# A change to a kernel

A Trainium2 kernel in raw Bass. Each change is traced through the code before it is run; then its result is given, and at the end why.

## The inputs

From the reference program:

~~~python
D_MODEL = 2048
BATCH = 1
SEQ = 256
DEPTH = 2
DEC_BATCH = 8
DEC_SEQ = 8
PAST_LEN = 2048
PAGE_SIZE = 128
W_GLA = 3 * D_MODEL // 8
W_LRU = 3 * D_MODEL // 8
W_RET = D_MODEL - W_GLA - W_LRU
H_GLA = 4
DV_GLA = W_GLA // H_GLA
DK_GLA = DV_GLA // 2
GLA_RANK = 16
GLA_TAU = 16.0
H_LRU = 8
BLK_LRU = W_LRU // H_LRU
LRU_CONV = 4
LRU_C = 8.0
H_RET = 4
DK_RET = W_RET // H_RET
DV_RET = W_RET // H_RET
ROPE_BASE = 10000.0
D_FF = 5632
FFN_CONV = 3
CHUNK = 64
EPS = 1e-6
IN_SIZES = (H_GLA * DK_GLA, H_GLA * DK_GLA, W_GLA, GLA_RANK, W_GLA, W_LRU, W_LRU, W_RET, W_RET, W_RET, W_RET)
N_IN = sum(IN_SIZES)
kernel_name = "hymba_gla_rglru_retention_convffn_step"
~~~

The reference program's inputs, by name, type and shape:

~~~text
x_prompt: float32 [1, 256, 2048]
x_sample: float32 [8, 8, 2048]
state_gla: float32 [2, 8, 4, 96, 192]
state_ret: float32 [2, 8, 4, 128, 128]
state_lru: float32 [2, 8, 768]
state_lru_conv: float32 [2, 8, 3, 768]
state_ffn_conv: float32 [2, 8, 2, 11264]
c_prompt: float32 [1, 2048]
c_sample: float32 [8, 2048]
norm1_g: float32 [2, 2048]
norm2_g: float32 [2, 2048]
final_g: float32 [2048]
w_ada: float32 [2, 2048, 12288]
b_ada: float32 [2, 12288]
w_in: float32 [2, 2048, 5904]
gla_w_alpha: float32 [2, 16, 384]
gla_b_alpha: float32 [2, 384]
gla_norm_g: float32 [2, 768]
lru_conv_w: float32 [2, 4, 768]
lru_conv_b: float32 [2, 768]
lru_w_a: float32 [2, 8, 96, 96]
lru_b_a: float32 [2, 768]
lru_w_x: float32 [2, 8, 96, 96]
lru_b_x: float32 [2, 768]
lru_lambda: float32 [2, 768]
ret_norm_g: float32 [2, 512]
w_out: float32 [2, 2048, 2048]
ffn_w_up: float32 [2, 2048, 11264]
ffn_conv_w: float32 [2, 3, 11264]
ffn_conv_b: float32 [2, 11264]
ffn_w_down: float32 [2, 5632, 2048]
~~~

## The kernel

This version passes the check below. Parts that the changes do not touch are left out, as marked.

~~~python
import concourse.bass as bass
from concourse import mybir
from concourse.alu_op_type import AluOpType as ALU
from contextlib import ExitStack
from dataclasses import dataclass
import math
D = 2048
DEPTH = 2
SEQ = 256
NS, TS = 8, 8
T = SEQ + NS * TS
W3 = 768
WR = 512
H = 4
DK, DV = 96, 192
DR = 128
RANK = 16
D_FF = 5632
P = 128
KC = D // P
NB_FF = 2 * D_FF // P
GB = NB_FF // 8
EPS = 1e-6
QSCALE = DK ** -0.5
SP = slice(0, SEQ)
SS = slice(SEQ, T)
PARTS = (8, 8, 6)
FULL = ((0, 128), (128, 128))
LOOK = 4
LAG = 2
AHEAD = 2
ADA_COLS = 1024
SUPERS = 6 * D // ADA_COLS
FIRST = (0, 2)
KT, KVS, RKT_AT = range(39, 72, 10), range(41, 72, 10), range(109, 119, 3)
BEHIND_KT, AMID_KVS, BEHIND_RKT = 0.25, 0.5, 0.25
LATE = (6, 7, 8, 9)
C_N1, C_N2, C_BADA = 0, 16, 32
C_GN, C_CW, C_CB, C_BA, C_BX, C_LAM, C_RN, C_FG, C_AL = 128, 134, 158, 164, 170, 176, 182, 186, 202
C_FF = 256
SH1, SC1, GA1, SH2, SC2 = (16 * i for i in range(5))
LEVELS = (64, 32, 16, 8, 4, 2, 1, 0)
def ga2(l):
    return 80 + 16 * l
def mod_at(l, s):
    return ga2(l) + 8 * (s - 10) if s >= 10 else 8 * s
def gla_segments(h):
    if h % 2 == 0:
        return [(h // 2 * 3, 0, 128, 0), (h // 2 * 3 + 1, 0, 64, 128)]
    return [(h // 2 * 3 + 1, 64, 64, 0), (h // 2 * 3 + 2, 0, 128, 64)]
# ... lines 51 to 66 left out
    def w_in(kind, i, col, width=256, widths=FULL):
        return Panel(kind, l, i, "w_in", l * D, KC, 0, "H", col, width, widths)
    def blocks(block, col, n):
        return [w_in("z", block + 2 * i, col + 256 * i) for i in range(n)]
    def out(part, q, k0, nk):
        return Panel(part, l, q, "w_out", l * D + 128 * k0, nk, k0, "M", 256 * q)
    def low_half(p):
        return Panel(p.kind + "a", l, p.i, p.mat, p.row, KC // 2, 0, p.act, p.col, p.width, p.widths)
    def high_half(p):
        return Panel(p.kind, l, p.i, p.mat, p.row + D // 2, KC // 2, KC // 2, p.act, p.col, p.width, p.widths)
# ... lines 77 to 94 left out
def hole(w):
    if w in KT:
        return BEHIND_KT
    if w in KVS:
        return AMID_KVS
    return BEHIND_RKT if w in RKT_AT else 0
def visits(l):
    heads = [33 + 10 * h + k for h in range(H) for k in (0, 2, 4, 6, 8)]
    if l == 0:
        return [15, 17, 19, 21, 23, 25, 27, 28] + heads + [73, 74, 76, 77, 79, 80, 82, 83, 85, 86, 88, 89, 91, 92, 94, 95, 97, 98, 100, 101,
                         103, 104, 106, 107, 109, 111, 112, 113, 115, 116, 117, 118, 119, 121, 122, 123]
    return heads + [73, 75, 77, 84, 92, 96, 98, 100, 109, 112, 115, 121]
def stream():
# ... lines 108 to 110 left out
    for l in range(DEPTH):
        for half, some in enumerate(layer_panels(l)):
# ... lines 113 to 137 left out
            for at, p in enumerate(some):
                if p in (some[0], panels.get(("qk", 0, 0))):
                    order += [(x, u) for u in range(p.nk // 4) for x in some[at:at + 2]]
                elif (p, 0) not in order:
                    order += [(p, u) for u in range(p.nk // 4)]
            later = []
            for _, of, x in beside.pop(-1, []):
                count += 1
                marks.append((len(grans), "A", of, x, count, len(units)))
                units.append(("A", of, x, count))
            for w, (p, u) in enumerate(order):
                while later and later[0][0] <= w - AHEAD:
                    _, a, mark = later.pop(0)
                    marks[mark] += (len(units),)
                    units.append(a)
# ... lines 153 to 156 left out
                for kind, of, x in beside.pop(w, []):
                    if kind == "A":
                        count += 1
                        later.append((w, ("A", of, x, count), len(marks)))
                    marks.append((len(grans) + (hole(w) if kind == "A" and half == 0 else 0), kind, of, x, count))
            for _, a, mark in later:
                marks[mark] += (len(units),)
                units.append(a)
# ... lines 165 to 182 left out
def job_table():
    par = [f"par{i}" for i in range(7)]
    order = [(0, "c")] + [(0, f"x{t}_{k}") for t in range(3) for k in range(4)] + [(0, n) for n in par] + [(0, "ss1")]
    order += [(0, f"first{s}") for s in FIRST]
    for l in range(DEPTH):
        order += [(l, n) for n in mixer_jobs()] + [(l, f"hist{j}") for j in range(3)] + [(l, "ss2")]
        if l + 1 < DEPTH:
            order.append((l + 1, "par0"))
        order += [(l, f"xo{j}") for j in range(6)]
        order += [(l + 1, n) for n in (par[1:] if l + 1 < DEPTH else []) + ["ss1"]]
    order += [(0, f"y{t}_{k}") for k in range(4) for t in range(3)]
    return {name: i for i, name in enumerate(order)}
# ... lines 195 to 212 left out
def build(nc, I, O):
    f32, f32r, u8 = mybir.dt.float32, mybir.dt.float32r, mybir.dt.uint8
    ACT = mybir.ActivationFunctionType
    PANEL, GRAN, UNITS, MARKS = stream()
    JOB = job_table()
    POS = positions(PANEL)
    NG = len(GRAN)
    ctx = ExitStack()
    with ctx:
        base = (nc.sbuf_base + 31) // 32 * 32
        spot = [base]
        def at(name, shape, dt, offset):
            return nc.alloc_sbuf_tensor_at(name, shape, dt, offset=offset)
        def new(name, shape, dt):
            size = math.prod(shape[1:]) * (1 if dt == u8 else 4)
            t = at(name, shape, dt, spot[0])
            spot[0] += (size + 31) // 32 * 32
            return t
        X = new("X", [P, KC, T], f32)
        HH = new("HH", [P, KC, T], f32r)
        HL = new("HL", [P, KC, T], f32r)
        m_at = spot[0]
        MH = new("MH", [P, KC, T], f32r)
        ML = new("ML", [P, KC, T], f32r)
        RAW = new("RAW", [P, 4, 4, 256], f32)
        WHI = new("WHI", [P, 4, 2, 256], f32r)
        WLO = new("WLO", [P, 4, 2, 256], f32r)
        z_at = spot[0]
        Z = new("Z", [P, 48, T], f32)
        CST = new("CST", [P, 244], f32)
        PAR = new("PAR", [P, 608], f32)
        MOD = new("MOD", [P, 112, 9], f32)
        CACT = new("CACT", [P, KC, 32], f32)
        RS = new("RS", [P, T], f32)
        TMP2 = new("TMP2", [P, 2, 64], f32)
        KEEP = new("KEEP", [P, T], f32)
        ROWS = new("ROWS", [P, 256], f32)
        EB = new("EB", [DK, 2, 10], f32)
        C8 = new("C8", [P, 3, 6], f32)
        H0 = new("H0", [P, 6, 8], f32)
        EO = new("EO", [P, 2, DV], f32)
        assert spot[0] <= nc.sbuf_usable_end, (spot[0], nc.sbuf_usable_end)
        IDENT, ONES = CST[:, 0:128], CST[:, 128:129].broadcast_to([P, 128])
        HIND = CST[:, 132:156].rearrange("p (t h) -> p t h", h=4)
        RIND = CST[:, 156:172].rearrange("p (t h) -> p t h", h=4)
        SEL = CST[0:64, 172:176]
        PICK = CST[:, 176:212]
        OWN = CST[:, 212:244]
        BLK = T * 4
        n_at = m_at - 2 * KC * BLK
        l_at = m_at - KC * BLK
        XIN = at("XIN", [P, 3, D], f32, n_at)
        SROWS = at("SROWS", [P, len(FIRST), 256], f32, m_at)
        CIN = at("CIN", [9, D], f32, z_at + 34 * BLK)
        SQ = at("SQ", [P, KC, T], f32, l_at)
        STG = at("STG", [P, 7, 128], f32, z_at + 22 * BLK)
        NT = at("NT", [P, 6, T], f32, z_at + 26 * BLK)
        SL = at("SL", [P, W3], f32, z_at + 28 * BLK)[32:64]
        WAL = at("WAL", [RANK, H * DK], f32, z_at + 32 * BLK)
        VTM = at("VTM", [P, 3, W3], f32, m_at)
        MSK = at("MSK", [P, 8, 192], f32, m_at)
        BC = at("BC", [DK, H, T], f32, m_at + 9216)
        DE = at("DE", [DK, H, T], f32, m_at + 14336)
        QP = at("QP", [DK, 2, T], f32, m_at + 19456)
        KP = at("KP", [DK, 2, T], f32, m_at + 22016)
        LA2 = at("LA2", [DK, H, T], f32, m_at + 19456)
        ATT = at("ATT", [P, 2, T], f32, m_at + 24576)
        ST = at("ST", [DK, 10, DV], f32, m_at + 27136)
        KTM = at("KTM", [P, 3, DK], f32, m_at + 34816)
        KTMM = at("KTMM", [64, 4, DK], f32, m_at + 35968)
        GM = at("GM", [P, 8, 192], u8, m_at + 39040)
        assert 39040 + 1536 <= 2 * KC * BLK
        OSQ = at("OSQ", [P, 6, T], f32, m_at + 9216)
        GLR = at("GLR", [RANK, T], f32, m_at + 9216)
        HR = [at("HRG", [H, 2, T], f32, m_at + 17920), at("HRR", [H, 2, T], f32, z_at + 26 * BLK)]
        GW = [at("GWA", [P, 6, 192], f32, m_at + 28160), at("GWX", [P, 6, 192], f32, m_at + 32768)]
        OLC = at("OLC", [27, W3], f32, z_at + 28 * BLK)
        RVT = [at("RVT0", [P, WR], f32, m_at + 15360), at("RVT1", [P, WR], f32, m_at + 17408),
               at("RVT2", [64, WR], f32, m_at + 35840)]
        XE = at("XE", [P, 6, 347], f32, z_at + 40 * BLK)
        CY = at("CY", [P, 344], f32, z_at + 40 * BLK + 8352)
        LCO = at("LCO", [P, 6, 27], f32, z_at + 26 * BLK)
        AA = at("AA", [P, 6, T], f32, z_at)
        U0 = at("U0", [P, 6, 8], f32, z_at + 7 * BLK + 192)
        LHO = at("LHO", [P, 6, 9], f32, z_at + 7 * BLK + 1056)
        GI = at("GI", [P, 6, T], f32, z_at + 8 * BLK)
        GR = at("GR", [P, 6, T], f32, z_at + 14 * BLK)
        XC = at("XC", [P, 6, T], f32, z_at + 20 * BLK)
        OLH = at("OLH", [9, W3], f32, z_at + 5632)
        ROT = at("ROT", [P, 2, H, T], f32, m_at + 7680)
        RAT = at("RAT", [P, 2, T], f32, z_at + 18 * BLK)
        RKT = at("RKT", [P, 3, DR], f32, z_at + 20 * BLK)
        RKM = at("RKM", [64, 4, DR], f32, z_at + 22 * BLK)
        RQE = at("RQE", [P, 2, T], f32, z_at + 30 * BLK)
        RG = at("RG", [P, H, T], f32, z_at + 8 * BLK)
        COS = at("COS", [P, T], f32, z_at + 44 * BLK)
        SIN = at("SIN", [P, T], f32, z_at + 45 * BLK)
        RD = at("RD", [P, H, 192], f32, n_at + 2560)
        QD = at("QD", [P, H, T], f32, n_at + 5632)
        KD = at("KD", [P, 2, H], f32, n_at + 10752)
        RST = at("RST", [P, H, 10, DR], f32, l_at)
        STF = at("STF", [P, 1408], f32, z_at)
        HIST = at("HIST", [P, NB_FF, 16], f32, z_at + 36 * BLK)
        XO = at("XO", [P, GB, 18, 8], f32, z_at + 41 * BLK)
        EXT = at("EXT", [P, 4, 338], f32, z_at)
        YC = at("YC", [P, 4, 338], f32, z_at + 5 * BLK)
        HF = at("HF", [P, 2, T], f32, z_at + 10 * BLK)
        OUTF = at("OUTF", [P, 1408], f32, z_at + 12 * BLK)
        OUTP = at("OUTP", [16, 1408], f32, z_at + 17 * BLK)
        YO = at("YO", [P, 3, D], f32, m_at)
        PS = ctx.enter_context(nc.psum_tensor("PS", [P, 8, 512], f32))
        def sem(name):
            return ctx.enter_context(nc.semaphore(name))
# ... lines 326 to 358 left out
        decay_ready = sem("decay_ready")
        qk_ready = sem("qk_ready")
        ktm_ready = sem("ktm_ready")
        ktmm_ready = sem("ktmm_ready")
# ... lines 363 to 405 left out
        silu_done = sem("silu_done")
        hid_f32 = sem("hid_f32")
        hid_hi = sem("hid_hi")
        hid_ready = sem("hid_ready")
        xo_rows = sem("xo_rows")
        rows_out = sem("rows_out")
        yn_ready = sem("yn_ready")
        y_rows = sem("y_rows")
        y_out = sem("y_out")
        block = ctx.enter_context(nc.Block())
        def job_value(name, l):
            return JOB[l, name] + 1
        def bank(name, l):
            return PS[:, 4 + JOB[l, name] % 3, :]
        def freed(name, l):
            return bank_free[JOB[l, name] % 3]
        def pair_of(p):
            return PS[:, p.n % 2 * 2:p.n % 2 * 2 + 2]
        def evicted(p):
            return pair_free[p.n % 2], p.n // 2 + 1
        def ffn_pairs():
            first = 0
            for p, n in enumerate(PARTS):
                yield p, n, first
                first += n
        tiles = [(slice(0, 128), 128), (slice(128, 256), 128), (slice(256, 320), 64)]
        def rows2(ap):
            return ap.rearrange("l k n -> (l k) n")
        WEIGHTS = {n: rows2(I[n]) for n in ("w_in", "w_out", "ffn_w_up", "ffn_w_down")}
        w_ada = rows2(I["w_ada"])
        VT = [(t, k) for t in range(3) for k in range(2)]
        @block.sync
        def _(sp):
            for i, (kind, a, b, value) in enumerate(UNITS):
                if i >= 4:
                    was, _, _, freed_at = UNITS[i - 4]
                    if was == "A":
                        sp.wait_ge(ada_used, freed_at)
                    else:
                        sp.wait_ge(split_ready, freed_at)
                if kind == "A":
                    row, col = a * D + P * (b % KC), ADA_COLS * (b // KC)
                    sp.dma_start(RAW[:, i % 4].rearrange("p c n -> p (c n)"),
                                 w_ada[row:row + P, col:col + ADA_COLS]).then_inc(raw_loaded[i % 4], 16)
                else:
                    row = a.row + 512 * b
                    src = WEIGHTS[a.mat][row:row + 512, a.col:a.col + a.width].rearrange("(c p) n -> p c n", p=P)
                    sp.dma_start(RAW[:, i % 4, :, 0:a.width], src).then_inc(raw_loaded[i % 4], 16)
        @block.gpsimd
        def _(pool):
            def hold(s, v):
                pool.wait_ge(s, v)
                pool.sem_inc(credits, 1)
            def params(l):
                def rows(name, tile, r0, n, width=128):
                    src = I[name]
                    if len(src.shape) == 3:
                        src = src.rearrange("l a n -> l (a n)")
                    src = src[l:l + 1, :].rearrange("o (k p) -> (o k) p", p=width)
                    pool.dma_start(STG[r0:r0 + n, tile, 0:width], src).then_inc(params_in, 16)
# ... lines 466 to 482 left out
            def sum_squares(n):
                for i in range(1, 7):
                    pool.wait_ge(sq_ready, 8 * n + i + 1)
                    op = nc.gpsimd.tensor_tensor(SQ[:, 0:2], SQ[:, 0:2], SQ[:, 2 * i:2 * i + 2], ALU.add)
                    if i < 6:
                        nc.gpsimd.drain()
                op.then_inc(sum_ready, 1)
# ... lines 490 to 498 left out
            for l in range(DEPTH):
# ... lines 500 to 502 left out
                pool.dma_start(SL[24:32], I["state_lru"][l]).then_inc(sl_in, 16)
                def by_head(ap, h):
                    return ap[l, :, h, :, :].rearrange("b d v -> d b v")
                def gla_load(h):
                    pool.dma_start(ST[:, 0:NS, :], by_head(I["state_gla"], h)).then_inc(state_in, 16)
# ... lines 508 to 570 left out
        def _(act):
            A = nc.scalar.activation
            made, passed, marks = [0], [0], [0]
            def drain():
                nc.scalar.drain()
            def signal(s, n=1):
                nc.scalar.drain().then_inc(s, n)
            def his_below(end):
                for g in range(made[0], min(end, NG)):
                    p, c, u = GRAN[g]
                    if c % 4 == 0:
                        act.wait_ge(raw_loaded[u % 4], 16 * (u // 4 + 1))
                    if g >= 4:
                        act.wait_ge(split_used, g - 3)
                    A(WHI[:, g % 4], RAW[:, u % 4, c % 4:c % 4 + 2, :], ACT.Copy).then_inc(hi_ready, 1)
                made[0] = max(made[0], min(end, NG))
# ... lines 587 to 614 left out
            def ada_rows(to):
                while marks[0] < len(MARKS) and MARKS[marks[0]][0] <= to:
                    _, kind, _, x, count = MARKS[marks[0]][:5]
                    if kind == "A" and x % KC == KC - 1:
                        act.wait_ge(ada_used, count)
                        A(ROWS[:], PS[:, 7, 0:256], ACT.Copy).then_inc(rows_ready, 1)
                    marks[0] += 1
            def his_to(to):
                for g in range(passed[0], to):
                    ada_rows(g)
                    his_below(g + 1 + LOOK)
                    if GRAN[g][0].end == g + 1:
                        evict(GRAN[g][0])
                passed[0] = max(passed[0], to)
                ada_rows(to)
            def take(name, l, out, cols, rows=slice(0, P), func=ACT.Copy, **kw):
                act.wait_ge(job_done, job_value(name, l))
                src = bank(name, l)[rows, cols[0]:cols[1]]
                if len(out.shape) == 3:
                    src = src.rearrange("p (a b) -> p a b", a=out.shape[1])
                return A(out, src, func, **kw)
            def squares(i):
                A(SQ[:, 2 * i:2 * i + 2], X[:, 2 * i:2 * i + 2], ACT.Square).then_inc(sq_ready, 1)
            def root(value):
                act.wait_ge(ms_ready, value)
                A(RS[:], RS[:], ACT.Sqrt).then_inc(rms_ready, 1)
            def hn_his(l, n, sc, sh, pairs, on):
                for i in pairs:
                    act.wait_ge(hn_f32, 16 * l + 8 * n + i + 1)
                    s = i % 3 * 2
                    for j in range(2):
                        c = 2 * i + j
                        A(NT[:, s + j, SP], NT[:, s + j, SP], ACT.Identity, scale=MOD[:, sc + c, 0:1], bias=MOD[:, sh + c, 0:1])
                    drain()
                    A(HH[:, 2 * i:2 * i + 2], NT[:, s:s + 2], ACT.Copy).then_inc(hn_hi, 1)
                    on(i)
            def hn_all(l, n, sc, sh, first):
                his_below(first + LOOK)
                hn_his(l, n, sc, sh, range(8), lambda i: his_below(first + 2 * i if i >= 3 else 0))
            def gla_decay(l, h, k):
                n = T if LEVELS[k] <= 4 else SEQ
                act.wait_ge(diff_ready, l * 32 + 8 * h + k + (2 if k == 6 else 1))
                A(DE[:, k % 2, 0:n], DE[:, k % 2, 0:n], ACT.Abs)
                drain()
                A(DE[:, k % 2, 0:n], DE[:, k % 2, 0:n], ACT.Exp, scale=-1.0).then_inc(decay_ready, 1)
            def gla(l):
                e = POS[l, "alpha0"]
                his_to(e - LAG)
                act.wait_ge(alpha_in, l + 1)
                A(LA2[:], DE[:], ACT.Abs)
                A(C8[:, 0, :], PAR[:, C_LAM:C_LAM + 6], ACT.Abs)
                his_to(e - LAG + 1)
# ... lines 667 to 676 left out
                for h in range(H):
                    for k in range(1, 7):
                        gla_decay(l, h, k)
                        if k == 5:
                            act.wait_ge(diff_ready, l * 32 + 8 * h + 7)
                            A(DE[:, 2, :], DE[:, 2, :], ACT.Exp)
                            A(DE[:, 3, :], BC[:, h, :], ACT.Exp)
                            A(EB[:, h % 2, 0:2], BC[:, h, 127:256:128], ACT.Exp)
                            A(EB[:, h % 2, 2:10], BC[:, h, 263:320:8], ACT.Exp)
# ... lines 686 to 858 left out
        def _(dve):
            V = nc.vector
            HHf, MHf = HH[:].bitcast(f32), MH[:].bitcast(f32)
            made, passed, marks, turned = [0], [0], [0], [0]
            def drain():
                V.drain()
            def signal(s, n=1):
                V.drain().then_inc(s, n)
            def los_below(end):
                for g in range(made[0], min(end, NG)):
                    _, c, u = GRAN[g]
                    dve.wait_ge(hi_ready, g + 1)
                    V.tensor_tensor(WLO[:, g % 4], RAW[:, u % 4, c % 4:c % 4 + 2, :], WHI[:, g % 4].bitcast(f32),
                                    ALU.subtract).then_inc(split_ready, 1)
                made[0] = max(made[0], min(end, NG))
# ... lines 874 to 889 left out
            def add_half(p):
                low, src = PANEL[p.kind + "a", p.l, p.i], pair_of(p)
                dve.wait_ge(split_used, p.end)
                dve.wait_ge(*evicted(low))
                if p.kind == "qk":
                    z = Z[0:DK, 2 * p.i:2 * p.i + 2, :]
                    V.scalar_tensor_tensor(z, src[0:DK, :, 0:T], QSCALE if p.i < 2 else 1.0, z,
                                           ALU.mult, ALU.add).then_inc(pair_free[p.n % 2], 1)
                else:
                    z = Z[:, p.i:p.i + 2, :]
                    V.tensor_tensor(z, src[:, :, 0:T], z, ALU.add).then_inc(pair_free[p.n % 2], 1)
            def scale_by(sc, c):
                drain()
                V.scalar_tensor_tensor(MOD[:, sc:sc + 8, :], MOD[:, sc:sc + 8, :], 1.0,
                                       PAR[:, c:c + 8].unsqueeze(2).broadcast_to([P, 8, 9]), ALU.add, ALU.mult)
                drain()
            def modulation(l, s, src, done):
                first = mod_at(l, s)
                V.tensor_tensor(MOD[:, first:first + 8, :], src.rearrange("p (m s) -> p m s", s=9),
                                PAR[:, C_BADA + 8 * s:C_BADA + 8 * s + 8].unsqueeze(2).broadcast_to([P, 8, 9]),
                                ALU.add).then_inc(done, 1)
                if s in (2, 3):
                    scale_by(SC1 + 8 * (s - 2), C_N1 + 8 * (s - 2))
                if s in (8, 9):
                    scale_by(SC2 + 8 * (s - 8), C_N2 + 8 * (s - 8))
            def ada_rows(to):
                while marks[0] < len(MARKS) and MARKS[marks[0]][0] <= to:
                    _, kind, l, s = MARKS[marks[0]][:4]
                    if kind == "M":
                        turned[0] += 1
                        dve.wait_ge(mod_done, turned[0])
                        modulation(l, s, PS[:, 7, 256:328], mod_free)
                    marks[0] += 1
# ... lines 923 to 936 left out
            def job_wait(name, l):
                dve.wait_ge(job_done, job_value(name, l))
            def job(name, l):
                los_to(POS[l, name] - LAG)
                job_wait(name, l)
                return bank(name, l)
            def rms(name, l, value):
                job_wait(name, l)
                V.tensor_scalar(RS[:], bank(name, l)[:, 0:T], 1.0 / D, EPS, ALU.mult, ALU.add).then_inc(freed(name, l), 1)
                signal(ms_ready)
                dve.wait_ge(rms_ready, value)
                V.reciprocal(RS[:], RS[:])
                drain()
            def apply_norm(l, n, sc, sh, pairs, on):
                def low(i):
                    dve.wait_ge(hn_hi, l * 16 + 8 * n + i + 1)
                    V.tensor_tensor(HL[:, 2 * i:2 * i + 2], NT[:, i % 3 * 2:i % 3 * 2 + 2], HHf[:, 2 * i:2 * i + 2],
                                    ALU.subtract).then_inc(hn_ready, 2)
# ... lines 955 to 963 left out
                    if i > pairs[0]:
                        low(i - 1)
                    on(i)
                low(pairs[-1])
                drain()
            def norm_all(l, n, sc, sh, first):
                los_below(first + LOOK)
                apply_norm(l, n, sc, sh, range(8), lambda i: los_below(first + 2 * i - 2 if i >= 4 else 0))
            def take_par(i, l):
                c, n, np_ = ((0, 128, P), (128, 74, P), (256, 88, P), (344, 88, P), (432, 88, P), (520, 88, P), (C_AL, 4, DK))[i]
                job_wait(f"par{i}", l)
                V.tensor_copy(PAR[0:np_, c:c + n], bank(f"par{i}", l)[0:np_, 0:n]).then_inc(freed(f"par{i}", l), 1)
            def gla(l):
                for h in range(H):
                    b = job(f"alpha{h}", l)
                    V.tensor_scalar(DE[:, h, :], b[0:DK, 0:T], PAR[0:DK, C_AL + h:C_AL + h + 1], None,
                                    ALU.add).then_inc(freed(f"alpha{h}", l), 1)
                V.tensor_scalar(C8[:, 1, :], PAR[:, C_LAM:C_LAM + 6], -1.0, 0.0, ALU.mult, ALU.max)
                signal(alpha_in)
                los_to(POS[l, "alpha0"] + LAG)
                dve.wait_ge(softp, l + 1)
                V.scalar_tensor_tensor(DE[:], DE[:], 0.0, LA2[:], ALU.min, ALU.subtract)
                V.tensor_tensor(C8[:, 2, :], C8[:, 0, :], C8[:, 1, :], ALU.add)
                drain()
                V.tensor_scalar(DE[:], DE[:], 1.0 / 16.0, None, ALU.mult)
                V.tensor_scalar(C8[:, 2, :], C8[:, 2, :], -8.0, None, ALU.mult)
                drain()
                for h in range(H):
                    V.tensor_tensor_scan(BC[:, h, :], KEEP[0:DK, :], DE[:, h, :], 0.0, ALU.mult, ALU.add)
                    if h % 2:
                        los_to(POS[l, "alpha0"] + LAG + 2 + h)
                for i in range(4):
                    dve.wait_ge(*evicted(PANEL["qk", l, i]))
                drain()
                def diff(h, k):
                    hs, n = LEVELS[k], T if LEVELS[k] <= 4 else SEQ
                    b = BC[:, h, 0:n].rearrange("p (n m) -> p n m", m=2 * hs)
                    V.tensor_tensor(DE[:, k % 2, 0:n].rearrange("p (n m) -> p n m", m=2 * hs), b,
                                    b[:, :, hs - 1:hs].broadcast_to([DK, n // (2 * hs), 2 * hs]),
                                    ALU.subtract).then_inc(diff_ready, 1)
                def to_end(h):
                    for view, m in ((SP, 128), (SS, TS)):
                        b = BC[:, h, view].rearrange("p (n m) -> p n m", m=m)
                        op = V.tensor_tensor(DE[:, 2, view].rearrange("p (n m) -> p n m", m=m),
                                             b[:, :, m - 1:m].broadcast_to([DK, b.shape[1], m]), b, ALU.subtract)
                    op.then_inc(diff_ready, 1)
                def pick(h, k):
                    name, s = f"lev{h}_{k}", h % 2
                    b = job(name, l)
                    drain()
                    dve.sem_inc(picks, 1)
                    op = V.copy_predicated(ATT[:, s, SP].rearrange("p (a t) -> p a t", a=2),
                                           GM[:, k:k + 1, 0:128].broadcast_to([P, 2, 128]),
                                           b[:, SP].rearrange("p (a t) -> p a t", a=2))
                    if LEVELS[k] <= 4:
                        op = V.copy_predicated(ATT[0:64, s, SS], GM[0:64, k, 128:192], b[0:64, SS])
                    op.then_inc(freed(name, l), 1)
# ... lines 1021 to 1035 left out
                def conv_state():
                    b = job("lcv", l)[:, 0:192].rearrange("p (j c) -> p j c", j=6)
                    V.memset(XE[:, :, 0:3], 0.0)
                    V.tensor_copy(xs[:, :, :, 0:3], b[:, :, 0:24].rearrange("p j (b k) -> p j b k", k=3))
                    V.tensor_copy(H0[:], b[:, :, 24:32]).then_inc(freed("lcv", l), 1)
                    drain()
                    dve.wait_ge(xe_ready, l + 1)
                    V.tensor_copy(LCO[:, :, 0:3], XE[:, :, 256:259])
                    V.tensor_copy(LCO[:, :, 3:27].rearrange("p j (b k) -> p j b k", k=3), xs[:, :, :, 8:11])
                    signal(lco_ready)
                def conv(j):
                    w = [PAR[:, C_CW + 6 * k + j:C_CW + 6 * k + j + 1] for k in range(4)]
                    V.tensor_scalar(CY[:], XE[:, j, 0:344], w[0], PAR[:, C_CB + j:C_CB + j + 1], ALU.mult, ALU.add)
                    drain()
                    for k in (1, 2):
                        V.scalar_tensor_tensor(CY[:], XE[:, j, k:k + 344], w[k], CY[:], ALU.mult, ALU.add)
                        drain()
                    V.scalar_tensor_tensor(XC[:, j, SP], XE[:, j, 3:259], w[3], CY[:, SP], ALU.mult, ALU.add)
                    V.scalar_tensor_tensor(XC[:, j, SS].rearrange("p (b k) -> p b k", k=TS), xs[:, j, :, 3:11], w[3],
                                           CY[:, 256:344].rearrange("p (b k) -> p b k", k=11)[:, :, 3:11], ALU.mult, ALU.add)
                    drain()
                dve.wait_ge(masks_ready, l + 1)
                diff(0, 0)
                for h in range(H):
                    V.memset(ATT[:, h % 2, :], 0.0)
                    for k in range(7):
                        n = T if LEVELS[k] <= 4 else SEQ
                        if k == 1:
                            drain()
                        if k < 6:
                            diff(h, k + 1)
                        if k == 4:
                            to_end(h)
                        dve.wait_ge(decay_ready, l * 32 + 8 * h + k + (2 if k == 6 else 1))
                        V.tensor_tensor(QP[:, k % 2, 0:n], Z[0:DK, h, 0:n], DE[:, k % 2, 0:n], ALU.mult).then_inc(qk_ready, 1)
                        V.tensor_tensor(KP[:, k % 2, 0:n], Z[0:DK, 4 + h, 0:n], DE[:, k % 2, 0:n], ALU.mult).then_inc(qk_ready, 1)
                        if k == 6 and h + 1 < H:
                            drain()
                            diff(h + 1, 0)
                        if k:
                            pick(h, k - 1)
                        elif h:
                            new_state(h - 1)
                        if h >= 2 and k in (1, 3, 5):
                            conv(3 * (h - 2) + k // 2)
                    if h == 3:
                        signal(xc_ready)
                    V.tensor_tensor(KP[:, 1, :], Z[0:DK, 4 + h, :], DE[:, 2, :], ALU.mult).then_inc(qk_ready, 1)
                    V.tensor_tensor(QP[:, 1, :], Z[0:DK, h, :], DE[:, 3, :], ALU.mult).then_inc(qk_ready, 1)
                    pick(h, 6)
                    pick(h, 7)
                    signal(att_ready)
                    if h == 1:
                        conv_state()
                    los_to(POS[l, f"kt{h}"] - LAG)
                    dve.wait_ge(ktm_ready, l * 8 + h + 1)
                    V.tensor_tensor(KTMM[:], KTM[0:64, 2:3, :].broadcast_to([64, 4, DK]),
                                    SEL.unsqueeze(2).broadcast_to([64, 4, DK]), ALU.mult).then_inc(ktmm_ready, 1)
                    dve.wait_ge(state_in, l * 64 + 16 * (h + 1))
                new_state(H - 1)
            def head_sums(n, name, l, width):
                b = job(name, l)
                V.tensor_scalar(HR[n][:, 1, :], b[0:H, 0:T], 1.0 / width, EPS, ALU.mult, ALU.add).then_inc(freed(name, l), 1)
                signal(hms_ready)
            def head_root(n, l):
                dve.wait_ge(hrms_ready, l * 2 + n + 1)
                V.reciprocal(HR[n][:, 0, :], HR[n][:, 1, :]).then_inc(hrs_ready, 1)
            def head_scale(l, bcs, c, z0, gate, count, gates):
                for j in range(count):
                    name = f"{bcs}{j}"
                    b = job(name, l)
                    V.scalar_tensor_tensor(Z[:, z0 + j, :], b[:, 0:T], PAR[:, c + j:c + j + 1],
                                           Z[:, z0 + j, :], ALU.mult, ALU.mult).then_inc(freed(name, l), 1)
                drain()
                dve.wait_ge(gates_ready, gates)
                V.tensor_tensor(Z[:, z0:z0 + count, :], Z[:, z0:z0 + count, :], Z[:, gate:gate + count, :], ALU.mult).then_inc(mix_f32, 1)
# ... lines 1112 to 1251 left out
            V.memset(CACT[:], 0.0).then_inc(cond_zero, 1)
            for t, (tok, n) in enumerate(tiles):
                for k in range(4):
                    job_wait(f"x{t}_{k}", 0)
                    V.tensor_copy(X[:, 4 * k:4 * k + 4, tok],
                                  bank(f"x{t}_{k}", 0).rearrange("p (j t) -> p j t", j=4)[:, :, 0:n]).then_inc(freed(f"x{t}_{k}", 0), 1)
            signal(x_first)
# ... lines 1259 to 1291 left out
        def _(pe):
            passed, marks, turned = [0], [0], [0]
            def mm(out, w, x, start, stop):
                return nc.tensor.matmul(out, w, x, start=start, stop=stop)
            def more(out, w, x):
                return nc.tensor.matmul(out, w, x, start=False, stop=True, skip_group_check=True)
            def begin(name, l):
                i = JOB[l, name]
                if i >= 3:
                    pe.wait_ge(freed(name, l), i // 3)
                return bank(name, l)
            def turn(name, l, pieces, row=0):
                begin(name, l)
                pe.sem_inc(turns, 1)
                for out, src in pieces:
                    end = row + src.shape[0]
                    op = nc.tensor.transpose(out, src, IDENT[row:end, row:end])
                op.then_inc(job_done, 1)
            def ada_unit(u, b, k):
                pe.wait_ge(raw_loaded[u % 4], 16 * (u // 4 + 1))
                w = RAW[:, u % 4].rearrange("p c n -> p (c n)").rearrange("p (b j n) -> p b j n", b=2, j=4)
                for j in range(4):
                    op = mm(PS[32 * j:32 * j + 32, b, 0:256].rearrange("p (b n) -> p b n", b=2),
                            CACT[:, k, :], w[:, :, j, :], k == 0, k == KC - 1)
                op.then_inc(ada_used, 1)
            def ada_turn(rows, out):
                for m in range(2):
                    op = mm(out[:, 36 * m:36 * m + 36], rows[:, 128 * m:128 * m + 128], PICK, True, True)
                return op
            def ada(to):
# ... lines 1322 to 1346 left out
            def weights(to):
                for g in range(passed[0], to):
# ... lines 1349 to 1355 left out
                    ah, al = (HH, HL) if p.act == "H" else (MH, ML)
                    for kk in range(2):
                        k = p.k0 + c + kk
                        for j, (c0, w) in enumerate(p.widths):
                            hi, lo = WHI[:, s, kk, c0:c0 + w], WLO[:, s, kk, c0:c0 + w]
                            mm(dst[0:w, j, 0:T], hi, ah[:, k, :], c + kk == 0, False)
                            mm(dst[0:w, j, 0:T], hi, al[:, k, :], False, False)
                            op = mm(dst[0:w, j, 0:T], lo, ah[:, k, :], False, c + kk == p.nk - 1)
                    op.then_inc(split_used, 1)
                passed[0] = max(passed[0], to)
                ada(to)
            def reach(name, l):
                weights(POS[l, name])
            def mean_square(name, l, n):
                b = begin(name, l)
                pe.wait_ge(sum_ready, n + 1)
                for k in range(2):
                    mm(b[:, 0:T], ONES, SQ[:, k, :], k == 0, False)
                pe.wait_ge(sq_ready, 8 * n + 8)
                for k in (KC - 2, KC - 1):
                    op = mm(b[:, 0:T], ONES, SQ[:, k, :], False, k == KC - 1)
                op.then_inc(job_done, 1)
            def par(i, l):
                r, c = ((128, 128), (74, 128), (88, 128), (88, 128), (88, 128), (88, 128), (4, DK))[i]
                turn(f"par{i}", l, [(bank(f"par{i}", l)[0:c, 0:r], STG[0:r, i, 0:c])])
            def by_sequence(name, l, q, state, width):
                b = begin(name, l)
                for r in range(2):
                    for j in range(4):
                        op = mm(b[32 * j:32 * j + 32, width * r:width * r + width], q[:, SEQ + 32 * r:SEQ + 32 * r + 32],
                                state[:, 4 * r + j, :], True, True)
                op.then_inc(job_done, 1)
            def own_rows(b, c, m):
                for r in range(2):
                    op = more(b[:, SEQ + 32 * r:SEQ + 32 * r + 32], EO[:, r, c:c + m], OWN)
                return op
            def gla(l):
                for h in range(H):
                    reach(f"alpha{h}", l)
                    if h == 0:
                        pe.wait_ge(params_in, 272 * (l + 1))
                        pe.wait_ge(*evicted(PANEL["glr", l, 0]))
                    b = begin(f"alpha{h}", l)
                    mm(b[0:DK, 0:T], WAL[:, DK * h:DK * h + DK], GLR[:], True, True).then_inc(job_done, 1)
                for h in range(H):
                    s = h % 2
                    for k in range(8):
                        reach(f"lev{h}_{k}", l)
                        b = begin(f"lev{h}_{k}", l)
                        if k < 7:
                            pe.wait_ge(qk_ready, l * 64 + 16 * h + 2 * k + 2)
                            q, kk = QP[:, k % 2, :], KP[:, k % 2, :]
                        else:
                            q, kk = Z[0:DK, h, :], Z[0:DK, 4 + h, :]
                        for tok, n in (tiles if LEVELS[k] <= 4 else tiles[0:2]):
                            op = mm(b[0:n, tok], kk[:, tok], q[:, tok], True, True)
                        op.then_inc(job_done, 1)
                        if h == 0 and k < 6:
                            t, half = VT[k]
                            reach(f"vt{t}_{half}", l)
                            if k < 2:
                                for i in (8, 10, 12):
                                    pe.wait_ge(*evicted(PANEL["z", l, i]))
                            tok, n = tiles[t]
                            b = bank(f"vt{t}_{half}", l)
                            turn(f"vt{t}_{half}", l, [(b[0:n, 128 * j:128 * j + 128], Z[:, 8 + 4 * half + j, tok])
                                                      for j in range(4 - 2 * half)])
                    if h == 1:
                        reach("lcv", l)
                        pe.wait_ge(sl_in, l * 32 + 32)
                        b = bank("lcv", l)
                        turn("lcv", l, [(b[:, 32 * j:32 * j + 32], SL[:, 128 * j:128 * j + 128]) for j in range(6)], 32)
                    if h == 2:
                        for k in range(2):
                            reach(f"lco{k}", l)
                            if k == 0:
                                pe.wait_ge(lco_ready, l + 1)
                            b = bank(f"lco{k}", l)
                            turn(f"lco{k}", l, [(b[0:27, 128 * j:128 * j + 128], LCO[:, 4 * k + j, :]) for j in range(4 - 2 * k)])
                    reach(f"oe{h}", l)
                    pe.wait_ge(qk_ready, l * 64 + 16 * h + 16)
                    pe.wait_ge(state_in, l * 64 + 16 * (h + 1))
                    by_sequence(f"oe{h}", l, QP[:, 1, :], ST, DV)
                    reach(f"kt{h}", l)
                    b = bank(f"kt{h}", l)
                    turn(f"kt{h}", l, [(b[0:n, DK * t:DK * t + DK], KP[:, 1, tok]) for t, (tok, n) in enumerate(tiles)])
                    ada(passed[0] + BEHIND_KT)
                    reach(f"kv{h}_0", l)
# ... lines 1444 to 1447 left out
                    b = begin(f"kv{h}_0", l)
                    mm(b[0:DK, 0:DV], KTM[:, 0, :], VTM[:, 0, v0:v0 + DV], True, True).then_inc(job_done, 1)
                    for i, (_, r0, m, c) in enumerate(gla_segments(h)):
                        reach(f"o{h}_{i}", l)
# ... lines 1452 to 1456 left out
                        v = slice(v0 + c, v0 + c + m)
                        mm(b[:, 0:128], VTM[:, 0, v], ATT[:, s, 0:128], True, True)
                        mm(b[:, 128:256], VTM[:, 1, v], ATT[:, s, 128:256], True, False)
                        mm(b[:, 128:256], ST[:, 8, c:c + m], QP[:, 1, 128:256], False, True)
                        mm(b[:, 256:320], VTM[0:64, 2, v], ATT[0:64, s, 256:320], True, True)
                        own_rows(b, c, m).then_inc(job_done, 1)
                    reach(f"kv{h}_1", l)
                    b = begin(f"kv{h}_1", l)
                    mm(b[0:DK, 0:DV], KTM[:, 1, :], VTM[:, 1, v0:v0 + DV], True, True).then_inc(job_done, 1)
                    pe.wait_ge(ktmm_ready, l * 8 + h + 1)
                    for i in range(2):
# ... lines 1468 to 1470 left out
                        for j in range(2):
                            for half in range(2):
                                r = slice(32 * half, 32 * half + 32)
                                op = mm(b[half][0:DK, DV * j:DV * j + DV], KTMM[r, 2 * i + j, :], VTM[r, 2, v0:v0 + DV], True, True)
                                if j:
                                    op.then_inc(job_done, 1)
                        if i == 0:
                            ada(passed[0] + AMID_KVS)
            def lru(l):
# ... lines 1480 to 1485 left out
                for j in range(6):
# ... lines 1487 to 1490 left out
                    h = j // 3 * 2
                    halves = ((h, 0, 64), (h + 1, 64, 64)) if j % 3 == 1 else ((h + j % 3 // 2, 0, 128),)
                    for hh, r, w in halves:
                        op = mm(b[r:r + w, 0:T], IDENT[0:H, hh:hh + 1].broadcast_to([H, w]), HR[0][:, 0, :], True, True)
                    op.then_inc(job_done, 1)
                pe.wait_ge(lru_in, l * 192 + 192)
                for j in range(6):
                    q, m = j // 3 * 3, j % 3
                    for g in range(2):
# ... lines 1500 to 1505 left out
                        for i, (k, c, r, w) in enumerate(parts):
                            args = b[r:r + w, 0:T], GW[g][:, q + k, c:c + w], XC[:, q + k, :]
                            op = more(*args) if i else mm(*args, True, True)
                        op.then_inc(job_done, 1)
                for t, (tok, n) in enumerate(tiles):
                    reach(f"rvt{t}", l)
                    if t == 0:
                        for i in (40, 42):
                            pe.wait_ge(*evicted(PANEL["z", l, i]))
                    b = bank(f"rvt{t}", l)
                    turn(f"rvt{t}", l, [(b[0:n, 128 * j:128 * j + 128], Z[:, 40 + j, tok]) for j in range(4)])
                for k in range(2):
                    reach(f"lho{k}", l)
# ... lines 1519 to 1522 left out
            def ret(l):
                for h in range(H):
# ... lines 1525 to 1529 left out
                    b = begin(f"rqk{h}", l)
                    for tok, n in tiles:
                        op = mm(b[0:n, tok], k[:, tok], q[:, tok], True, True)
                    op.then_inc(job_done, 1)
                    reach(f"rkt{h}", l)
                    b = bank(f"rkt{h}", l)
                    turn(f"rkt{h}", l, [(b[0:n, DR * t:DR * t + DR], k[:, tok]) for t, (tok, n) in enumerate(tiles)])
                    ada(passed[0] + BEHIND_RKT)
                    reach(f"roe{h}", l)
# ... lines 1539 to 1544 left out
                    b = begin(f"rkv{h}_0", l)
                    mm(b[:, 0:DR], RKT[:, 0, :], RVT[0][:, v], True, True).then_inc(job_done, 1)
                    reach(f"ro{h}", l)
                    pe.wait_ge(s1_ready, l * 8 + h + 5)
                    pe.wait_ge(eo_ready, l * 8 + h + 5)
                    b = begin(f"ro{h}", l)
                    mm(b[:, 0:128], RVT[0][:, v], RAT[:, s, 0:128], True, True)
                    mm(b[:, 128:256], RVT[1][:, v], RAT[:, s, 128:256], True, False)
                    mm(b[:, 128:256], RST[:, h, 8, :], RQE[:, s, 128:256], False, True)
                    mm(b[:, 256:320], RVT[2][:, v], RAT[0:64, s, 256:320], True, True)
                    own_rows(b, 0, DR).then_inc(job_done, 1)
                    reach(f"rkv{h}_1", l)
                    b = begin(f"rkv{h}_1", l)
                    mm(b[:, 0:DR], RKT[:, 1, :], RVT[1][:, v], True, True).then_inc(job_done, 1)
                    pe.wait_ge(ktmm_ready, l * 8 + h + 5)
                    pair = [f"rkvs{h}_{half}" for half in range(2)]
                    reach(pair[1], l)
                    b = [begin(name, l) for name in pair]
                    for j in range(4):
                        for half in range(2):
                            r = slice(32 * half, 32 * half + 32)
                            op = mm(b[half][:, DR * j:DR * j + DR], RKM[r, j, :], RVT[2][r, v], True, True)
                            if j == 3:
                                op.then_inc(job_done, 1)
# ... lines 1569 to 1574 left out
                for j in range(4):
# ... lines 1576 to 1578 left out
                    b = begin(f"rbc{j}", l)
                    mm(b[:, 0:T], IDENT[0:H, j:j + 1].broadcast_to([H, 128]), HR[1][:, 0, :], True, True).then_inc(job_done, 1)
            def out(l):
                for q in range(8):
                    weights(PANEL["outR", l, q].end)
                    if q < 3:
                        if q == 0:
                            pe.wait_ge(hist_in, 16 * l + 16)
                        b = bank(f"hist{q}", l)
                        turn(f"hist{q}", l, [(b[:, 128 * c:128 * c + 128], STF[:, 512 * q + 128 * c:512 * q + 128 * c + 128])
                                             for c in range((4, 4, 3)[q])])
                mean_square("ss2", l, 2 * l + 1)
# ... lines 1591 to 1641 left out
            for k in range(4):
                pe.wait_ge(yn_ready, 4 * k + 4)
                for t, (tok, n) in enumerate(tiles):
                    b = bank(f"y{t}_{k}", 0)
                    turn(f"y{t}_{k}", 0, [(b[0:n, 128 * j:128 * j + 128], SQ[:, 4 * k + j, tok]) for j in range(4)])
INS = ["x_prompt", "x_sample", "state_gla", "state_ret", "state_lru", "state_lru_conv", "state_ffn_conv", "c_prompt",
       "c_sample", "norm1_g", "norm2_g", "final_g", "w_ada", "b_ada", "w_in", "gla_w_alpha", "gla_b_alpha", "gla_norm_g",
       "lru_conv_w", "lru_conv_b", "lru_w_a", "lru_b_a", "lru_w_x", "lru_b_x", "lru_lambda", "ret_norm_g", "w_out",
       "ffn_w_up", "ffn_conv_w", "ffn_conv_b", "ffn_w_down"]
PAST = 2048
OUTS = [("y_p", (1, SEQ, D)), ("y_s", (NS, TS, D))]
# ... lines 1653 to 1655 left out
def constants():
# ... lines 1657 to 1674 left out
    masks = np.zeros((P, 8, 192), np.float32)
    for k, hs in enumerate(LEVELS):
        for n, c0 in ((128, 0), (64, 128)):
            s, t = np.arange(n)[:, None], np.arange(n)[None, :]
# ... lines 1679 to 1685 left out
    pos = np.concatenate([np.arange(SEQ), PAST + np.tile(np.arange(TS), NS)]).astype(np.float32)
# ... lines 1687 to 1693 left out
    local = np.concatenate([np.arange(SEQ) % 128, np.tile(np.arange(TS), NS)])
# ... lines 1695 to 1705 left out
def kernel(**inputs):
    import numpy as np
    import concourse.bacc as bacc
    from concourse.bass_utils import run_bass_kernel_spmd as run
    nc = bacc.Bacc("TRN2", target_bir_lowering=False, num_devices=1)
    arrays = {n: np.ascontiguousarray(inputs[n]) for n in INS}
    arrays.update(constants())
    I = {n: nc.dram_tensor(f"in_{n}", a.shape, mybir.dt.from_np(a.dtype), kind="ExternalInput").ap() for n, a in arrays.items()}
    O = {n: nc.dram_tensor(f"out_{n}", s, mybir.dt.float32, kind="ExternalOutput").ap() for n, s in OUTS}
    build(nc, I, O)
    r = run(nc, [{f"in_{n}": a for n, a in arrays.items()}], core_ids=[0])
    return tuple(r.results[0][f"out_{n}"] for n, _ in OUTS)
~~~

## The check

Each version is built for the chip and then run in the instruction-level simulator with its race detector on. The run must end, and the outputs must be finite and agree with the reference within bounds. A version can fail by a data race, a semaphore race, a deadlock, NaN or inf, wrong values, a read of memory that it has not written, or a refusal by the build. The simulator fills memory that was never written with NaN and refuses most reads of bytes that still belong to an earlier tile.

## Change 1, to the kernel above

~~~diff
--- before.py
+++ after.py
@@ -429,6 +429,8 @@
                 yield p, n, first
                 first += n
         tiles = [(slice(0, 128), 128), (slice(128, 256), 128), (slice(256, 320), 64)]
+        def halves(ap, k, i):
+            return ap.rearrange("p (b i m) -> p b i m", i=2, m=LEVELS[k])[:, :, i, :]
         def rows2(ap):
             return ap.rearrange("l k n -> (l k) n")
         WEIGHTS = {n: rows2(I[n]) for n in ("w_in", "w_out", "ffn_w_up", "ffn_w_down")}
@@ -987,6 +989,7 @@
                 drain()
                 V.tensor_scalar(DE[:], DE[:], 1.0 / 16.0, None, ALU.mult)
                 V.tensor_scalar(C8[:, 2, :], C8[:, 2, :], -8.0, None, ALU.mult)
+                V.memset(KP[:], 0.0)
                 drain()
                 for h in range(H):
                     V.tensor_tensor_scan(BC[:, h, :], KEEP[0:DK, :], DE[:, h, :], 0.0, ALU.mult, ALU.add)
@@ -1067,8 +1070,9 @@
                         if k == 4:
                             to_end(h)
                         dve.wait_ge(decay_ready, l * 32 + 8 * h + k + (2 if k == 6 else 1))
-                        V.tensor_tensor(QP[:, k % 2, 0:n], Z[0:DK, h, 0:n], DE[:, k % 2, 0:n], ALU.mult).then_inc(qk_ready, 1)
-                        V.tensor_tensor(KP[:, k % 2, 0:n], Z[0:DK, 4 + h, 0:n], DE[:, k % 2, 0:n], ALU.mult).then_inc(qk_ready, 1)
+                        earlier, later = (halves(DE[:, k % 2, 0:n], k, i) for i in range(2))
+                        V.tensor_tensor(halves(QP[:, k % 2, 0:n], k, 1), halves(Z[0:DK, h, 0:n], k, 1), later, ALU.mult).then_inc(qk_ready, 1)
+                        V.tensor_tensor(halves(KP[:, k % 2, 0:n], k, 0), halves(Z[0:DK, 4 + h, 0:n], k, 0), earlier, ALU.mult).then_inc(qk_ready, 1)
                         if k == 6 and h + 1 < H:
                             drain()
                             diff(h + 1, 0)
@@ -1408,7 +1412,10 @@
                         else:
                             q, kk = Z[0:DK, h, :], Z[0:DK, 4 + h, :]
                         for tok, n in (tiles if LEVELS[k] <= 4 else tiles[0:2]):
-                            op = mm(b[0:n, tok], kk[:, tok], q[:, tok], True, True)
+                            if k < 7:
+                                op = mm(halves(b[0:n, tok], k, 1), kk[:, tok], halves(q[:, tok], k, 1), True, True)
+                            else:
+                                op = mm(b[0:n, tok], kk[:, tok], q[:, tok], True, True)
                         op.then_inc(job_done, 1)
                         if h == 0 and k < 6:
                             t, half = VT[k]
~~~

### Trace

**Step 1. The hunks.**
- Hunk 1 adds `halves(ap, k, i)`: a view of `p (b i m)` with m = `LEVELS[k]`, keeping half i. Geometry only.
- Hunk 2 adds `V.memset(KP[:], 0.0)` in the DVE's `gla`, between two scalings and a `drain()`. Bytes m_at+22016 to m_at+24576, partitions 0 to 95.
- Hunk 3 makes the two products of level k write only halves: QP the later, KP the earlier. The two `qk_ready` increments stay.
- Hunk 4 makes the PE's level matmul for k < 7 stream only the later-half columns of `q`, and write only those columns of `b`. `job_done` is unchanged; banks 4 to 6.

**Step 2. Shapes of `halves`.** `LEVELS` is (64, 32, 16, 8, 4, 2, 1, 0). At k = 0, n = 256 and m = 64, so the DVE view is [96, 2, 64]; each 128-wide tile gives one block, [96, 1, 64], against an output of [128, 1, 64]. At k = 4, n = 320 and m = 4: 40 blocks of 8, and the third tile has 64 / 8 = 8 blocks. At k = 6, m = 1: 160 blocks for the DVE, 64 or 32 per tile for the PE. Every division is exact, because the 64-wide tile runs only when `LEVELS[k] <= 4`. For k = 7 m would be 0, but the PE tests `if k < 7` and the DVE loop is `range(7)`. No illegal shape arises.

**Step 3. Names.** Does `halves` get shadowed? The PE's `lru` assigns `halves = ((h, 0, 64), ...)`, local to that function; the printed `gla` bodies do not assign it. The generator in `earlier, later = (...)` is consumed at once, so k and h have their present values. `later` in `stream` is another function's variable.

**Step 4. Operand legality.** The DVE products have three views of one shape, [96, n/(2m), m], all fp32, all in SBUF starting at partition 0, so no start-quadrant difference between the inputs. The matmul's moving operand is a strided SBUF read with partitions from dim 0, at most 64 columns; its output is fp32 within one bank. The Trainium skill's PSUM page prices a non-contiguous PSUM pattern in speed; it does not forbid it. The stationary operand `kk[:, tok]` is as before.

**Step 5. The memset and LA2.** LA2 is 4 × 320 × 4 = 5120 bytes at m_at+19456, so it ends at 24576 and covers QP and KP. Can the memset destroy LA2 before it is read? The DVE waits `softp`, reads LA2 in `V.scalar_tensor_tensor(DE[:], DE[:], 0.0, LA2[:], ...)`, then drains; the memset comes after that drain. ACT's writes of LA2 come before `softp` as far as printed; lines 667 to 676, which hold the rest of that sequence, are left out. HRG reaches m_at+20480 and RVT1 ends at 19456, both below KP. The memset's following `drain()` precedes every product, so the next DVE writes to KP, and the PE's reads behind `qk_ready`, come after zeros have landed. The memset runs once per layer, so layer 1's reuse of the region is covered too.

**Step 6. What the PE reads from KP.** Level 0, head 0: slot 0 columns 0–63 and 128–191 are products; 64–127 and 192–255 are zeros. Level 2 writes columns whose position within 32 is below 16; the rest of slot 0 keeps level 0's keys or zeros. Level 4 is the first to use columns 256–319 of slot 0; their later halves are zeros from the memset. Level 5 does the same in slot 1. At head 1, slot 1 holds head 0's full to-end product in unwritten places. So stale rows are read, but every one is a finite product or zero. They make garbage only in output rows s belonging to a later half.

**Step 7. What the PE reads from QP.** Half of each QP slot is unwritten at first, or holds LA2 remains. Is it read? The matmul takes `halves(q[:, tok], k, 1)`, exactly what the DVE wrote. Block alignment agrees between the n-wide view and the tile view, since tiles start at 0, 128 and 256, multiples of 2m. `oe` reads `QP[:, 1, :]` after `V.tensor_tensor(QP[:, 1, :], Z..., DE[:, 3, :], ...)`, a full write; `kt` likewise reads a fully rewritten `KP[:, 1, :]`.

**Step 8. Do the garbage scores reach ATT?** `pick` copies where GM[:, k] is set. The mask rule sits in lines 1679 to 1685, left out. The decay gives the meaning: `diff` subtracts the value at `hs - 1`, the last of the earlier half, and ACT takes exp(−|·|). With the absolute value, the product is the correct decay only for s in the earlier and t in the later half; in any other pair the old code's value would be wrong as well. The passing version therefore needs masks limited to (earlier s, later t) of one block, with the diagonal at level 7. Later rows and earlier columns are not selected.

**Step 9. Unwritten PSUM columns.** `pick` still passes the whole of `b[:, SP]` to `copy_predicated`, including earlier-half columns this job did not write. Were those bytes ever written? Jobs rotate by index modulo 3. Index 0 is `c`; x0_0 to x0_3 are 1 to 4, x1_0 to x1_3 are 5 to 8. The DVE reads all of `bank(...)` for those tiles as [P, 4, 128], so each of banks 4, 5 and 6 has had all 512 columns on 128 partitions defined. The stale values are finite jobs' results, and a predicated copy does not take unselected ones. A `first_mm` matmul clears bits, not data, by the Trainium skill's PSUM page; tile 1's start already cleared tile 0's bits before the passing read of tile 0, so that read does not rest on the bits.

**Step 10. Ordering of slots.** At k = 2 the DVE writes slot 0; iteration 1 executed `pick(h, 0)`, whose `job` waits for level 0's `job_done`, so the PE's reads of slot 0 are over. At k = 6, `pick(h, 4)` ran in iteration 5. The to-end write of KP slot 1 follows `pick(h, 5)` in iteration 6. The next head's k = 1 write follows `dve.wait_ge(ktm_ready, l * 8 + h + 1)`, after the transpose. Older stale columns in a bank were written by earlier PE jobs, before the `job_done` value awaited; matmuls complete in program order.

**Step 11. Semaphore counts.** Per head `qk_ready` gets 14 from levels plus 2 from the to-end pair, 16, as the PE's `16 * h + 2 * k + 2` and `16 * h + 16` demand. The memset carries no increment. `freed` and `job_done` are as before.

**Step 12. Weighing.** No printed line yields a failure. The riskiest access is `copy_predicated` over bank columns not written by the current job; the full-bank x transposes close it against NaN, and the level's decay formula closes it against wrong selection. The remaining doubt is the left-out mask lines. The forecast is a pass.

Verdict before the run: it passes the check (chance of passing: 86 in 100).

### Result

The version passed the check. It also gave the right result on a Trainium2 chip.

## Why change 1 passed

A near version read memory that it had not written, or went out of bounds:

~~~text
RuntimeError: Attempt to read data for sbuf tensor KP_83 (id: 40) accessed memory that's potentially conflicting with
  - LA2_84 (line 225, 
~~~

From that version to this one:

~~~diff
--- before.py
+++ after.py
@@ -990,4 +990,5 @@
                 V.tensor_scalar(DE[:], DE[:], 1.0 / 16.0, None, ALU.mult)
                 V.tensor_scalar(C8[:, 2, :], C8[:, 2, :], -8.0, None, ALU.mult)
+                V.memset(KP[:], 0.0)
                 drain()
                 for h in range(H):
~~~

The change writes only half of each slot per level: `halves(KP[:, k % 2, 0:n], k, 0)`. The PE still loads `kk[:, tok]`, every column of the tile, as the stationary operand. At head 0, level 0, m = 64, columns 64–127 and 192–255 of slot 0 have had no product written. `KP` lies at m_at+22016 to m_at+24576, inside `LA2` (m_at+19456 to m_at+24576), so those bytes would still be `LA2`'s.

`V.memset(KP[:], 0.0)` closes this. It follows the drain after the DVE's last printed read of `LA2`, and the next `drain()` puts it ahead of the products and of the `qk_ready` increments the PE awaits. `QP` needs no fill: the PE streams `halves(q[:, tok], k, 1)`, only what was written.

The near version lacks only that line. Its message names `KP` against `LA2`. The first such read is likely head 0's level-0 matmul; the message is cut off before naming it. The rule comes from the check: most reads of bytes that still belong to an earlier tile are refused, and the PE's read of `KP` is one.

Stale key columns affect only score rows of later-half keys. For the result to hold, `copy_predicated` with `GM` must drop them. The mask lines are left out, but the correct outputs agree. On a chip the near version would probably drop finite `LA2` remains in the same way; not run.

The trace in hindsight. Steps 5 to 7 decided it: `LA2`'s 5120 bytes cover `KP`, the memset sits between two drains, and `QP` is read only where written. One sentence of step 8 goes too far: for t at `hs - 1`, the last earlier-half column, the difference is zero, so the product is the correct decay for s in the earlier half too, and the decay formula alone does not force masks that leave that column out. Recounted: `LA2` ends at 24576, `HRG` at 20480, `RVT1` at 19456; `qk_ready` gains 14 + 2 = 16 per head. Step 12 ranks the `copy_predicated` columns as the riskiest access, while the near version's run broke at `KP`, which step 6 had closed. Step 8 rested on left-out mask lines and step 5 partly on lines 667 to 676; the pass settles both for this input.

To carry over. When a producer is cut to write part of a buffer that shares bytes with another tensor, compare the columns written with the columns each matmul operand still reads, stationary and moving separately, and find who fills the rest after the old tensor's last read.
